# A change to a kernel

A Trainium2 kernel in Tile. Each change is traced through the code before it is run; then its result is given, and at the end why.

## The inputs

From the reference program:

~~~python
D_MODEL = 2048
BATCH = 1
SEQ = 256
DEPTH = 2
GRID_W = 64
CTX_LEN = 256
HEAD_DIM = 128
H_A = 4
WIN_H = 8
WIN_W = 16
H_B = 8
KV_B = 2
H_C = 4
DC = HEAD_DIM // 2
Q_BLOCK = 128
ROPE_THETA = 10000.0
EPS = 1e-6
A_W = H_A * HEAD_DIM
B_QW = H_B * HEAD_DIM
B_KW = KV_B * HEAD_DIM
C_W = H_C * HEAD_DIM
GATE_W = 3 * D_MODEL
SPLITS = (A_W, A_W, A_W, A_W, B_QW, B_KW, B_KW, B_QW, C_W, C_W, C_W, C_W, GATE_W)
N_IN = sum(SPLITS)
kernel_name = "hybrid_natten_gqa_diffattn_prefix_dit"
_drawn_inputs = setup_inputs
def setup_inputs(seed: int = 0) -> dict:
    key = jax.random.key(seed)
    ks = jax.random.split(key, 24)
    f32 = jnp.float32
    sd = D_MODEL ** -0.5
    def nrm(k, shape, s):
        return jax.random.normal(k, shape, f32) * s
    return {
        "x": nrm(ks[0], (BATCH, SEQ, D_MODEL), 1.0),
        "c": nrm(ks[1], (BATCH, D_MODEL), 1.0),
        "ctx": nrm(ks[2], (BATCH, CTX_LEN, D_MODEL), 1.0),
        "c_ctx": nrm(ks[3], (D_MODEL,), 1.0),
        "norm_w": 1.0 + nrm(ks[4], (DEPTH, D_MODEL), 0.02),
        "w_ada": nrm(ks[5], (DEPTH, D_MODEL, 3 * D_MODEL), 0.5 * sd),
        "b_ada": nrm(ks[6], (DEPTH, 3 * D_MODEL), 0.01),
        "w_in": nrm(ks[7], (DEPTH, D_MODEL, N_IN), sd),
        "b_gate": nrm(ks[8], (DEPTH, GATE_W), 0.01),
        "rpb": nrm(ks[9], (DEPTH, H_A, 2 * WIN_H - 1, 2 * WIN_W - 1), 0.02),
        "q_norm_w": 1.0 + nrm(ks[10], (DEPTH, HEAD_DIM), 0.02),
        "k_norm_w": 1.0 + nrm(ks[11], (DEPTH, HEAD_DIM), 0.02),
        "lam_q1": nrm(ks[12], (DEPTH, DC), 0.1),
        "lam_k1": nrm(ks[13], (DEPTH, DC), 0.1),
        "lam_q2": nrm(ks[14], (DEPTH, DC), 0.1),
        "lam_k2": nrm(ks[15], (DEPTH, DC), 0.1),
        "subln_w": 1.0 + nrm(ks[16], (DEPTH, HEAD_DIM), 0.02),
        "w_bo_a": nrm(ks[17], (DEPTH, A_W, D_MODEL), A_W ** -0.5),
        "w_bo_b": nrm(ks[18], (DEPTH, B_QW, D_MODEL), B_QW ** -0.5),
        "w_bo_c": nrm(ks[19], (DEPTH, C_W, D_MODEL), C_W ** -0.5),
        "w_out": nrm(ks[20], (DEPTH, D_MODEL, D_MODEL), sd),
        "final_norm_w": 1.0 + nrm(ks[21], (D_MODEL,), 0.02),
    }
def setup_inputs(seed=0):
    import zlib
    import numpy as np
    out = dict(_drawn_inputs(seed))
    spreads = {}
    factors = {'norm_w': 8.0,
     'b_ada': 8.0,
     'b_gate': 8.0,
     'rpb': 8.0,
     'q_norm_w': 8.0,
     'k_norm_w': 8.0,
     'lam_q1': 7.184,
     'lam_k1': 5.605,
     'lam_q2': 6.353,
     'lam_k2': 8.0,
     'subln_w': 8.0,
     'final_norm_w': 2.763}
    for name, (base, spread) in spreads.items():
        noise = np.random.default_rng([zlib.crc32(name.encode()), seed]).standard_normal(out[name].shape)
        drawn = base * np.exp(spread * noise) if base else spread * noise
        out[name] = __import__('jax').numpy.asarray(drawn.astype(out[name].dtype))
    for name, factor in factors.items():
        out[name] = (out[name] * factor).astype(out[name].dtype)
    return out
~~~

## The kernel

This version passes the check below. Parts that the changes do not touch are left out, as marked.

~~~python
import math
import numpy as np
import concourse.bacc as bacc
import concourse.bass as bass
import concourse.tile as tile
from concourse import mybir
from concourse.bass_utils import run_bass_kernel_spmd
from concourse.masks import make_identity
F32 = mybir.dt.float32
F32R = mybir.dt.float32r
AF = mybir.ActivationFunctionType
ALU = mybir.AluOpType
AX = mybir.AxisListType
P = 128
D = 2048
KT = D // P
T = 512
LAT = 256
DEPTH = 2
EPS = 1e-6
NEG = -1e30
GRID = 64
WIN_W = 16
AQ, AK, AV, AZ = 0, 512, 1024, 1536
BQ, BK, BV, BZ = 2048, 3072, 3328, 3584
CQ, CK, CV, CZ = 4608, 5120, 5632, 6144
GA, GB, GC = 6656, 8704, 10752
# ... lines 28 to 51 left out
JOBS = job_columns()
JOB_INDEX = {key: n for n, key in enumerate(JOBS)}
PARAM_COLS = {}
for _name, _width in (("norm_w", 16), ("b_ada", 48), ("b_gate", 48), ("q_norm", 1), ("k_norm", 1), ("subln", 1), ("final", 16)):
    PARAM_COLS[_name] = (sum(w for _, w in PARAM_COLS.values()), _width)
N_PARAM = sum(w for _, w in PARAM_COLS.values())
def rope_tables():
    pos = np.arange(LAT)
    row = (pos // GRID).astype(np.float32)
    col = (pos % GRID).astype(np.float32)
    def table(n):
        inv = np.float32(10000.0) ** (-np.arange(n, dtype=np.float32) / np.float32(n))
        ang = np.concatenate([row[:, None] * inv, col[:, None] * inv], axis=-1).astype(np.float32)
        return np.cos(ang).T.astype(np.float32), np.sin(ang).T.astype(np.float32)
# ... lines 66 to 73 left out
def window_mask():
    c = np.arange(GRID)
    start = np.clip(c - WIN_W // 2, 0, GRID - WIN_W)
    inside = (c[None] >= start[:, None]) & (c[None] < start[:, None] + WIN_W)
    m = np.where(inside, 0.0, NEG).astype(np.float32)
    return np.concatenate([m, m])
def pair_sum_selector():
    sel = np.zeros((P, 2), np.float32)
    for j in range(4):
        sel[32 * j, 0] = 1.0
        sel[32 * j + 1, 1] = 1.0
    return sel
class Stream:
    def __init__(self, free):
        self.clock = 0.0
        self.threads = []
        self.free = dict(free)
    def spawn(self, gen, delay=0.0):
        self.threads.append([self.clock + delay, None, gen])
    def ready(self, th):
        return th[1] is None or th[1]()
    def resume(self, th):
        try:
            got = next(th[2])
        except StopIteration:
            self.threads.remove(th)
            return
        delay, cond = got if isinstance(got, tuple) else (got, None)
        th[0], th[1] = self.clock + delay, cond
    def tick(self):
        for th in list(self.threads):
            if th[0] <= self.clock and self.ready(th):
                self.resume(th)
    def force(self, cond):
        while not cond():
            ready = [th for th in self.threads if self.ready(th)]
            assert ready, ("no thread can go on", self.free, [(t[2].__qualname__, t[2].gi_frame.f_lineno) for t in self.threads])
            th = min(ready, key=lambda t: t[0])
            self.clock = max(self.clock, th[0])
            self.resume(th)
    def need(self, **n):
        fits = lambda: all(self.free[k] >= v for k, v in n.items())
        while not fits():
            yield 0.0, fits
        self.take(**n)
    def take(self, **n):
        for k, v in n.items():
            self.free[k] -= v
            assert self.free[k] >= 0, k
    def give(self, **n):
        for k, v in n.items():
            self.free[k] += v
    def main_need(self, **n):
        self.force(lambda: all(self.free[k] >= v for k, v in n.items()))
        self.take(**n)
BUFS = {"v": 6, "qk": 6, "pt": 3, "p": 4, "n": 3, "e": 3, "f": 1}
BANKS = {"acc": 4, "s": 2, "t": 1, "o": 1}
AHEAD = 2
class Trunk:
    def __init__(self, tc, ins, out):
        self.tc, self.nc, self.i, self.out = tc, tc.nc, ins, out
        self.st = Stream({**BUFS, **BANKS, "x": 17, "norm": 1, "heads": 2})
    def open_pools(self, stack):
        tc = self.tc
        self.hp = stack.enter_context(tc.tile_pool(name="h", bufs=16))
        self.xp = stack.enter_context(tc.tile_pool(name="x", bufs=17))
        self.wp = stack.enter_context(tc.tile_pool(name="w", bufs=3))
        self.ap = stack.enter_context(tc.tile_pool(name="a", bufs=6))
        self.cp = stack.enter_context(tc.tile_pool(name="c", bufs=1))
        self.ps = stack.enter_context(tc.tile_pool(name="ps", bufs=1, space=bass.MemoryType.PSUM))
        self.dr = stack.enter_context(tc.tile_pool(name="dr", bufs=1, space=bass.MemoryType.DRAM))
        stack.enter_context(tc.manual_schedule())
    def buf(self, tag, name, shape=(P, T), dtype=F32):
        t = self.ap.tile(list(shape), dtype, tag=tag, bufs=BUFS[tag], name=name)
        return t
    def xt(self, name, dtype=F32):
        t = self.xp.tile([P, T], dtype, tag="x", name=name)
        return t
    def ht(self, name):
        t = self.hp.tile([P, 2, T], F32R, tag="h", name=name)
        return t
    def bank(self, name, tag="acc"):
        t = self.ps.tile([P, T], F32, tag=tag, bufs=BANKS[tag], name=name)
        return t
    def columns(self):
        t = self.ap.tile([P, 2], F32, tag="mz", bufs=6, name="mz")
        return t
    def split(self, hi, lo, src):
        self.nc.scalar.copy(hi, src)
        self.nc.vector.tensor_tensor(out=lo, in0=src, in1=hi.bitcast(F32), op=ALU.subtract)
    def mm(self, out, lhsT, rhs, start, stop):
        self.nc.tensor.matmul(out, lhsT=lhsT, rhs=rhs, start=start, stop=stop)
        n = rhs.shape[-1]
        if rhs.dtype == F32R:
            self.st.clock += max(213, 0.422 * n)
            if n == 256:
                self.st.clock -= 104
        else:
            self.st.clock += max(218, 1.68 * n)
    def mm_pairs(self, bank, steps, start, stop):
        for lh, _, r in steps:
            self.nc.tensor.matmul(bank.rearrange("p (a n) -> p a n", a=2), lhsT=lh, rhs=r, start=start, stop=False)
            self.st.clock += 216
            start = False
        yield
        for n, (_, ll, r) in enumerate(steps):
            self.mm(bank[:, LAT * n : LAT * n + LAT], ll, r[:, 0, :], False, stop and n == 1)
        yield
    def fold(self, bank, c0):
        t = self.buf("f", "fold", (P, LAT))
        o = LAT - c0
        self.nc.scalar.copy(t, bank[:, o : o + LAT])
        yield 700.0
        cs = slice(c0, c0 + LAT)
        self.nc.vector.tensor_tensor(out=bank[:, cs], in0=bank[:, cs], in1=t, op=ALU.add)
    def folded(self, bank, c0, then):
        yield from self.st.need(f=1)
        yield from self.fold(bank, c0)
        self.st.give(f=1)
        yield from then
    def mm3(self, out, lh, ll, rh, rl, start, stop):
        self.mm(out, lh, rh, start, False)
        self.mm(out, lh, rl, False, False)
        self.mm(out, ll, rh, False, stop)
    def load_block(self, c):
        c.raw = self.wp.tile(list(c.shape), F32, tag="raw", bufs=3, name="raw")
        self.nc.sync.dma_start(out=c.raw, in_=c.src)
        if c.pre is not None:
            c.pre()
    def split_high(self, c):
        c.w = self.wp.tile([P, 2] + list(c.shape[1:]), F32R, tag="wh", bufs=AHEAD + 1, name="wh")
        c.wh, c.wl = c.w[:, 0], c.w[:, 1]
        self.nc.scalar.copy(c.wh, c.raw)
    def split_low(self, c):
        self.nc.vector.tensor_tensor(out=c.wl, in0=c.raw, in1=c.wh.bitcast(F32), op=ALU.subtract)
    def stream(self, blocks):
        st = self.st
        n = len(blocks)
        done = {"load": 0, "high": 0, "low": 0}
        def upto(what, count):
            while done[what] < min(count, n):
                c = blocks[done[what]]
                done[what] += 1
                if what == "load":
                    self.load_block(c)
                elif what == "high":
                    upto("load", done[what])
                    self.split_high(c)
                else:
                    upto("high", done[what])
                    self.split_low(c)
        def cut(count, ahead=2):
            upto("low", count)
            upto("load", count + ahead)
        self.cut, self.cut_load = cut, lambda count: upto("load", count)
        self.start()
        for at, c in enumerate(blocks):
            c.n = at
            upto("low", at + 1)
            for step, _ in enumerate(c.body(c.w if c.both else c.wh, c.wl)):
                if not c.wave:
                    if step == 1:
                        upto("high", at + AHEAD + 1)
                    elif step == 4:
                        upto("low", at + AHEAD + 1)
                        upto("load", at + AHEAD + 4)
                st.tick()
        st.force(lambda: not st.threads)
    def constants(self):
        nc = self.nc
        c = self.cp
        self.ident = c.tile([P, P], F32, name="ident")
        make_identity(nc, self.ident)
        self.ones = c.tile([P, P], F32R, name="ones")
# ... lines 248 to 250 left out
        self.eps = c.tile([P, 1], F32, name="eps")
        nc.gpsimd.memset(self.eps, EPS)
        self.rope = c.tile([P, 4, LAT], F32, name="rope")
        self.mask = c.tile([P, GRID], F32, name="mask")
        self.sel = c.tile([P, 2], F32, name="sel")
        self.par = [c.tile([P, N_PARAM], F32, name=f"par{l}") for l in range(DEPTH)]
        self.one_b = c.tile([P, KT], F32, name="one_b")
        self.g = [c.tile([P, KT, 2], F32, name=f"g{l}") for l in range(DEPTH)]
        self.s = [c.tile([P, KT, 2], F32, name=f"s{l}") for l in range(DEPTH)]
        self.gate = [c.tile([P, KT, 2], F32, name=f"gate{l}") for l in range(DEPTH)]
        self.lam = [c.tile([P, 1], F32, name=f"lam{l}") for l in range(DEPTH)]
        self.part = c.tile([P, 64, 2, 2], F32, name="part")
    def par_col(self, l, name, n=0):
        at, _ = PARAM_COLS[name]
        return self.par[l][:, at + n : at + n + 1]
    def par_cols(self, l, name, a, b):
        at, _ = PARAM_COLS[name]
        return self.par[l][:, at + a : at + b]
    def scale_cols(self, l, name, f):
        cols = self.par_cols(l, name, 0, PARAM_COLS[name][1])
        self.nc.vector.tensor_scalar(out=cols, in0=cols, scalar1=f, scalar2=None, op0=ALU.mult)
    @staticmethod
    def lam_init(l):
        return 0.8 - 0.6 * math.exp(-0.3 * l)
    def late_constants(self):
# ... lines 276 to 281 left out
            yield 4000.0
            lv = self.buf("p", f"lv{l}", (P, 4, 64))
            lvs.append(lv)
            for j, n in enumerate(("lam_q1", "lam_k1", "lam_q2", "lam_k2")):
                nc.sync.dma_start(out=lv[:, j, :], in_=self.i[n][l : l + 1, :].to_broadcast([P, 64]))
        for l, lv in enumerate(lvs):
            yield 8000.0
            self.scale_cols(l, "b_gate", 0.5)
            self.scale_cols(l, "q_norm", P**-0.5)
            self.scale_cols(l, "subln", 0.5 * (1.0 - self.lam_init(l)))
            dots = self.cp.tile([P, 2], F32, name=f"ldot{l}")
            junk = self.buf("n", f"lj{l}", (P, 64))
            for j in range(2):
                nc.vector.scalar_tensor_tensor(out=junk, in0=lv[:, 2 * j, :], scalar=1.0, in1=lv[:, 2 * j + 1, :], op0=ALU.mult, op1=ALU.mult, accum_out=dots[:, j : j + 1])
            yield 3000.0
            ex = self.cp.tile([P, 2], F32, name=f"lexp{l}")
            nc.scalar.activation(ex, dots, AF.Exp)
            yield 3000.0
            nc.vector.tensor_tensor(out=self.lam[l], in0=ex[:, 0:1], in1=ex[:, 1:2], op=ALU.subtract)
            nc.vector.tensor_scalar(out=self.lam[l], in0=self.lam[l], scalar1=self.lam_init(l), scalar2=None, op0=ALU.add)
    def silu(self, out, x, th):
        nc = self.nc
        nc.scalar.activation(th, x, AF.Tanh, scale=0.5)
        nc.vector.tensor_scalar(out=th, in0=th, scalar1=0.5, scalar2=0.5, op0=ALU.mult, op1=ALU.add)
        nc.vector.tensor_tensor(out=out, in0=x, in1=th, op=ALU.mult)
    def silu_rows(self, vecs):
        nc = self.nc
        rows = {}
        for v in vecs:
            for half in range(2):
                r = rows[v, half] = self.buf("v", f"row{v}{half}", (P, 1024))
                nc.sync.dma_start(out=r, in_=self.i[("c_ctx", "c")[v]][0:1, 1024 * half : 1024 * half + 1024].to_broadcast([P, 1024]))
                yield 3000.0
        for r in rows.values():
            th = self.buf("qk", "rowt", (P, 1024))
            nc.scalar.activation(th, r, AF.Tanh, scale=0.5)
            yield 3000.0
            nc.vector.tensor_scalar(out=th, in0=th, scalar1=0.5, scalar2=0.5, op0=ALU.mult, op1=ALU.add)
            nc.vector.tensor_tensor(out=r, in0=r, in1=th, op=ALU.mult)
        return rows
    def ada_load(self, l, f, half):
        w = self.buf("qk", "wad", (P, 1024))
        self.nc.sync.dma_start(out=w, in_=self.i["w_ada_t"][l, f, half])
        return w
    def ada_dot(self, part, w, half, rows, vecs):
        for n, v in enumerate(vecs):
            junk = w if n == len(vecs) - 1 else self.buf("v", "junk", (P, 1024))
            self.nc.vector.scalar_tensor_tensor(out=junk, in0=w, scalar=1.0, in1=rows[v, half], op0=ALU.mult, op1=ALU.mult, accum_out=part[:, v, half : half + 1])
    def inv_sqrt_small(self, r, v):
        u = self.ap.tile([P, r.shape[-1]], F32, tag="ru", bufs=1, name="ru")
        for _ in self.inv_sqrt(r, v, u):
            pass
    def inv_sqrt(self, r, v, u):
        nc = self.nc
        I32 = mybir.dt.int32
        nc.vector.tensor_scalar(out=u.bitcast(I32), in0=v.bitcast(I32), scalar1=1, scalar2=None, op0=ALU.logical_shift_right)
        nc.vector.tensor_scalar(out=r.bitcast(I32), in0=u.bitcast(I32), scalar1=-1, scalar2=0x5F3759DF, op0=ALU.mult, op1=ALU.add)
        for _ in range(3):
            nc.vector.scalar_tensor_tensor(out=u, in0=r, scalar=-0.5, in1=r, op0=ALU.mult, op1=ALU.mult)
            nc.vector.tensor_tensor(out=u, in0=u, in1=v, op=ALU.mult)
            nc.vector.scalar_tensor_tensor(out=r, in0=u, scalar=1.5, in1=r, op0=ALU.add, op1=ALU.mult)
            yield
    def token_means(self, parts, tokens, tag):
        ms = self.bank("ms", tag)
        for t in tokens:
            for n, part in enumerate(parts):
                self.mm(ms[:, t : t + 1], part[:, P * t : P * t + P], self.ones[:, 0:1].bitcast(F32), n == 0, n == len(parts) - 1)
        return ms
    def mean_rows(self, sq, tag):
        parts = self.buf("n", "sqs", (P, 2, LAT), F32R)
        yield 600.0
        self.nc.scalar.copy(parts[:, 0], sq)
        yield 800.0
        self.nc.vector.tensor_tensor(out=parts[:, 1], in0=sq, in1=parts[:, 0].bitcast(F32), op=ALU.subtract)
        yield 800.0
        ms = self.bank("ms", tag)
        for n in range(2):
            self.mm(ms[:, :LAT], self.ones, parts[:, n], n == 0, n == 1)
        return ms
    def token_inverse(self, ms, tokens):
        n = slice(tokens[0], tokens[-1] + 1)
        v = self.ap.tile([P, 4], F32, tag="rv", bufs=1, name="rv")
        r = self.ap.tile([P, 4], F32, tag="rs", bufs=4, name="rs")
        for c, m in [(n, ms[:, n])] if not isinstance(ms, list) else [(slice(t, t + 1), ms[t][:, 0:1]) for t in tokens]:
            self.nc.vector.tensor_scalar(out=v[:, c], in0=m, scalar1=self.eps, scalar2=None, op0=ALU.add)
        self.inv_sqrt_small(r[:, n], v[:, n])
        return r
    def spread(self, r, tokens, tag):
        row = self.bank("row", tag)
        for t in tokens:
            self.mm(row[:, P * t : P * t + P], r[:, t : t + 1].to_broadcast([P, P]), self.ident, True, True)
        return row
    def token_rows(self, r, tokens, rstd, tag):
        row = self.spread(r, tokens, tag)
        cs = slice(P * tokens[0], P * tokens[-1] + P)
        self.nc.scalar.copy(rstd[:, cs], row[:, cs])
    def scale_x(self, kt, rstd, c0=0, c1=T):
        x = self.xs[kt][:, c0:c1]
        self.nc.vector.tensor_tensor(out=x, in0=x, in1=rstd[:, c0:c1], op=ALU.mult)
    def modulate(self, l, kt, c0=0, c1=T):
        nc = self.nc
        x = self.xs[kt]
        if c1 == T:
            self.h[kt] = self.ht(f"h{l}_{kt}")
        h = self.h[kt]
        hf = self.buf("e", "hf")
        for grp in range(c0 // LAT, c1 // LAT):
            cs = slice(LAT * grp, LAT * grp + LAT)
            nc.scalar.activation(hf[:, cs], x[:, cs], AF.Identity, bias=self.s[l][:, kt, grp : grp + 1], scale=self.g[l][:, kt, grp : grp + 1])
        nc.scalar.copy(h[:, 0, c0:c1], hf[:, c0:c1])
        self.hf[kt] = hf
    def modulate_low(self, kt, c0=0, c1=T):
        h = self.h[kt]
        self.nc.vector.tensor_tensor(out=h[:, 1, c0:c1], in0=self.hf[kt][:, c0:c1], in1=h[:, 0, c0:c1].bitcast(F32), op=ALU.subtract)
    def start(self):
# ... lines 397 to 417 left out
        sums = self.buf("n", "sums")
        def add(sq, first, last):
            for t in range(4):
                self.mm(ms[t][:, 0:1], sq[:, P * t : P * t + P], self.ones[:, 0:1].bitcast(F32), first, last)
        aside = (2, 5, 8)
        for kt in range(KT):
# ... lines 424 to 443 left out
    def load_mod(self):
        if self.mod_at < 4 * KT:
            kt, q = divmod(self.mod_at, 4)
            w = self.buf("qk" if self.mod_at % 2 else "v", "wss", (P, 4, 2 * P))
            self.nc.sync.dma_start(out=w, in_=self.i["w_mod"][kt, q])
            self.wss.append(w)
            self.mod_at += 1
    def ada_rows(self, kt, q):
        if kt >= KT:
            return
        if q == 0:
            self.rows = self.bank(f"ada{kt}", "t")
        w = self.wss.pop(0)
        for j in range(4):
            self.mm(self.rows[32 * j : 32 * j + 32, : 2 * P], self.sil[:, 4 * q + j, :], w[:, j, :], q == 0, q == 3)
        if q == 3:
            self.rowsb = self.buf("p", "rowsb", (P, 2 * P))
            self.nc.scalar.copy(self.rowsb, self.rows[:, : 2 * P])
    def ada_cols(self, kt):
        nc = self.nc
        col = self.bank(f"adac{kt}", "t")
        for j in range(2):
            self.mm(col[:, 2 * j : 2 * j + 2], self.rowsb[:, P * j : P * j + P], self.sel, True, True)
        nc.vector.tensor_scalar(out=self.g[0][:, kt, :], in0=col[:, 0:2], scalar1=self.one_b[:, kt : kt + 1], scalar2=self.par_col(0, "norm_w", kt), op0=ALU.add, op1=ALU.mult)
        nc.vector.tensor_scalar(out=self.s[0][:, kt, :], in0=col[:, 2:4], scalar1=self.par_col(0, "b_ada", kt), scalar2=None, op0=ALU.add)
    def wave_blocks(self, l):
        src = self.i["w_first"][l]
        st = self.st
        qs = slice(0, T) if l == 0 else slice(LAT, T)
        both = {}
        def rows(kt, j, wh, wl, cs=None):
            h, first, last = self.h[kt], kt == 0, kt == KT - 1
            if cs is None:
                cs = qs if j == 4 else slice(0, T)
            elif cs.start == 0:
                first = False
            c = slice(512 + P * (j - 4), 512 + P * (j - 3))
            self.mm3(self.wave[j][:, cs], wh[:, c], wl[:, c], h[:, 0, cs], h[:, 1, cs], first, last)
        def values(kt, tt, wh, wl):
            h, first, last = self.h[kt], kt == 0, kt == KT - 1
            t = slice(P * tt, P * tt + P)
            self.mm3(self.wave[tt], h[:, 0, t], h[:, 1, t], wh[:, 0:512], wl[:, 0:512], first, last)
        def between(kt, step):
            if l == 0:
# ... lines 488 to 513 left out
        def body(kt):
            def go(wh, wl):
                if kt == 0:
# ... lines 517 to 523 left out
                    else:
                        st.force(lambda: self.scaled[LAT])
                        self.cut(blocks[0].n + 3)
                if l == 1 and kt < 3:
                    both[kt] = wh, wl
                    for j in (4, 5, 6):
                        rows(kt, j, wh, wl, slice(LAT, T))
                        yield
                    for tt in (2, 3):
                        values(kt, tt, wh, wl)
                        yield
                    if kt == 2:
                        st.force(lambda: self.scaled[0])
                        for k in range(3):
                            for j in (5, 6):
                                rows(k, j, *both[k], slice(0, LAT))
                                yield
                            for tt in (0, 1):
# ... lines 542 to 548 left out
                if l == 0 and kt == 10:
                    st.spawn(self.late_constants())
                order = [(rows, 4), (rows, 5), (rows, 6)] + [(values, tt) for tt in range(4)]
                if kt == KT - 1:
                    order = order[3:4] + order[:3] + order[4:]
# ... lines 554 to 560 left out
        blocks = [Block(src[kt], (P, 896), body(kt)) for kt in range(KT)]
# ... lines 562 to 565 left out
        st = self.st
# ... lines 567 to 572 left out
            v["tiles"].append(self.buf("v", "v", (P, 1, 2, T), F32R))
# ... lines 574 to 590 left out
    def wave_value(self, acc, v, j):
        self.evac_split(acc, self.value_pair(v, j), (0, T))
        self.st.give(acc=1)
        v["done"] = len(v["tiles"]) == 4
        yield 0.0
    def value_pair(self, v, tt):
        per = 512 // v["width"]
        return v["tiles"][tt // per][:, tt % per]
    def job_blocks(self, key, l, cols, src, rhs, done):
        c0, c1 = cols
        box = {}
        def body(half):
            def go(wh, wl):
                if half == 0:
# ... lines 605 to 623 left out
    def in_blocks(self, l, key, cols, done):
        return self.job_blocks(key, l, cols, self.i["w_main"][l, JOB_INDEX[key]], lambda k: self.h[k], done)
# ... lines 626 to 649 left out
        blocks = [Block(src[n], (P, kk, width), body(n)) for n in range(nchunk)]
# ... lines 651 to 653 left out
    def evac_split(self, acc, dst, cols, scale=1.0):
        nc = self.nc
        c0, c1 = cols
        hi, lo = dst[:, 0, c0:c1], dst[:, 1, c0:c1]
        nc.scalar.activation(hi, acc[:, c0:c1], AF.Copy, scale=scale)
        nc.vector.scalar_tensor_tensor(out=lo, in0=acc[:, c0:c1], scalar=scale, in1=hi.bitcast(F32), op0=ALU.mult, op1=ALU.subtract)
    def new_values(self, width):
        return {"width": width, "tiles": [], "done": False, "heads": 0}
    def value(self, v, tt, part):
        per = 512 // v["width"]
        return v["tiles"][tt // per][:, tt % per, part, :]
# ... lines 665 to 670 left out
                v["tiles"].append(t)
# ... lines 672 to 679 left out
    def v_free(self, v):
        v["heads"] += 1
        if v["heads"] == (8 if v["width"] == 256 else 4):
            self.st.give(v=len(v["tiles"]))
    def rotate(self, x, t, table, half):
        nc = self.nc
        co, si = self.rope[:, table, :], self.rope[:, table + 1, :]
        for a in range(0, P, half):
            b = a + half if (a // half) % 2 == 0 else a - half
            nc.vector.tensor_tensor(out=t[b : b + half], in0=x[a : a + half], in1=si[a : a + half], op=ALU.mult)
            if a % 64:
                yield 500.0
        nc.vector.tensor_tensor(out=x, in0=x, in1=co, op=ALU.mult)
        nc.vector.tensor_tensor(out=x, in0=x, in1=t, op=ALU.add)
    def a_key(self, l, h, box):
        def done(acc):
            yield from self.st.need(qk=1)
            box["k"] = self.buf("qk", "ak", (P, 2, T), F32R)
            self.evac_split(acc, box["k"], (0, T))
            self.st.give(acc=1)
        return done
    def a_query(self, l, h, box, cols):
        def done(acc):
            yield from self.st.need(qk=1)
            q = self.buf("qk", "aq", (P, 2, T), F32R)
            self.evac_split(acc, q, cols, P**-0.5)
            self.st.give(acc=1)
            yield from self.st.need(e=1)
            self.bias[h] = self.bias_tile(l, h)
            self.start_head(l, "A", h, q, box.get("k", self.first_k), qk=2)
        return done
    def norm_rope(self, l, acc, cols, which, name, then):
        nc, st = self.nc, self.st
        c0, c1 = cols
        yield from st.need(norm=1)
        sq = self.buf("n", "bsq")
        nc.scalar.activation(sq[:, c0:c1], acc[:, c0:c1], AF.Square)
        x = self.buf("n", "bx")
        nc.scalar.mul(x[:, c0:c1], acc[:, c0:c1], self.par_col(l, which))
        st.give(acc=1)
        yield 1500.0
        yield from st.need(o=1)
        tokens = range(c0 // P, c1 // P)
        v = self.token_means([sq], tokens, "o")
        yield 1000.0
        r = self.token_inverse(v, tokens)
        yield 3500.0
        row = self.spread(r, tokens, "o")
        yield 1200.0
        nc.vector.tensor_tensor(out=x[:, c0:c1], in0=x[:, c0:c1], in1=row[:, c0:c1], op=ALU.mult)
        st.give(o=1)
        t = self.buf("n", "brot")
        yield from self.rotate(x[:, LAT:T], t[:, :LAT], 0, 64)
        yield from st.need(qk=1)
        yield 2500.0
        dst = self.buf("qk", name, (P, 2, T), F32R)
        nc.scalar.copy(dst[:, 0, c0:c1], x[:, c0:c1])
        yield 800.0
        nc.vector.tensor_tensor(out=dst[:, 1, c0:c1], in0=x[:, c0:c1], in1=dst[:, 0, c0:c1].bitcast(F32), op=ALU.subtract)
        st.give(norm=1)
        then(dst)
    def b_rope(self, l, acc, cols, then):
        nc, st = self.nc, self.st
        c0, c1 = cols
        yield from st.need(norm=1)
        sq = self.buf("n", "bsq")
        nc.scalar.activation(sq[:, c0:c1], acc[:, c0:c1], AF.Square)
        x = self.buf("n", "bx")
        nc.scalar.mul(x[:, c0:c1], acc[:, c0:c1], self.par_col(l, "q_norm"))
        st.give(acc=1)
        yield 1600.0
        yield from st.need(o=1)
        ms = self.token_means([sq], range(c0 // P, c1 // P), "o")
        yield 1500.0
        n = slice(c0 // P, c1 // P)
        rs = self.ap.tile([P, 4], F32, tag="rs", bufs=4, name="rs")
        v = self.ap.tile([P, 4], F32, tag="rv", bufs=1, name="rv")
# ... lines 757 to 760 left out
        st.give(o=1)
        yield from st.need(qk=1)
        dst = self.buf("qk", "bq", (P, 2, T), F32R)
        nc.scalar.copy(dst[:, 0, c0:c1], x[:, c0:c1])
        self.inv_sqrt_small(rs[:, n], v[:, n])
        nc.vector.tensor_tensor(out=dst[:, 1, c0:c1], in0=x[:, c0:c1], in1=dst[:, 0, c0:c1].bitcast(F32), op=ALU.subtract)
        st.give(norm=1)
        then(dst, rs)
    def c_rope(self, acc, cols, scale, then):
        c0, c1 = cols
        st = self.st
        yield from st.need(norm=1)
        x = self.buf("n", "cx")
        self.nc.scalar.activation(x[:, c0:c1], acc[:, c0:c1], AF.Copy, scale=scale)
        st.give(acc=1)
        yield 1000.0
        t = self.buf("n", "crot")
        yield from self.rotate(x[:, LAT:T], t[:, :LAT], 2, 32)
        yield from then(x)
        st.give(norm=1)
    def c_key(self, box):
        def then(x):
            yield from self.st.need(qk=1)
            k = self.buf("qk", "ck", (P, 2, T), F32R)
            self.nc.scalar.copy(k[:, 0, :], x)
            yield 700.0
            self.nc.vector.tensor_tensor(out=k[:, 1, :], in0=x, in1=k[:, 0, :].bitcast(F32), op=ALU.subtract)
            box["k"] = k
        return lambda acc: self.c_rope(acc, (0, T), 1.0, then)
    def c_query(self, l, h, box, cols):
        c0, c1 = cols
        def then(x):
            yield from self.st.need(qk=1)
            q = self.buf("qk", "cq", (P, 2, T), F32R)
            self.nc.scalar.copy(q[:, 0, c0:c1], x[:, c0:c1])
            yield 700.0
            self.nc.vector.tensor_tensor(out=q[:, 1, c0:c1], in0=x[:, c0:c1], in1=q[:, 0, c0:c1].bitcast(F32), op=ALU.subtract)
            self.start_head(l, "C", h, q, box["k"], qk=2)
        return lambda acc: self.c_rope(acc, cols, 0.125, then)
    def bias_tile(self, l, head):
        nc = self.nc
        rpb = self.i["rpb"]
        b = self.buf("e", f"bias{head}", (P, 2, 4, GRID))
        for t in range(2):
            for rr in range(2):
                at = (l * 4 + head) * GRID * 465 + (7 - (2 * t + rr)) * 31 + 15
                nc.sync.dma_start(out=b[64 * rr : 64 * rr + 64, t], in_=bass.AP(rpb.tensor, rpb.offset + at, [[464, GRID], [31, 4], [1, GRID]]))
        return b
    def mask_bias(self, b):
        for t in range(2):
            self.nc.vector.tensor_tensor(out=b[:, t], in0=b[:, t], in1=self.mask[:, None, :].to_broadcast([P, 4, GRID]), op=ALU.add)
    def start_head(self, l, kind, h, q, k, qk, rs=None):
        n = {"A": h, "B": 4 + h, "C": 12 + h}[kind]
        self.st.spawn(self.attend(l, kind, h, n, q, k, self.vals[kind], qk, rs), 4000.0)
    def attend(self, l, kind, h, n, q, k, v, qk, rs):
        nc, st = self.nc, self.st
        yield from st.need(heads=1, x=1)
        o = self.xt(f"o{l}_{n}")
        self.o[n] = o
# ... lines 820 to 824 left out
        groups = ((LAT, 4), (0, 2)) if l == 0 else ((LAT, 4),)
        box = {"left": len(groups)}
        for n_group, (c0, nkt) in enumerate(groups):
            st.spawn(self.group(l, kind, q, k, v, d0, o, bias, rs, c0, nkt, box), 2500.0 * n_group)
        yield 0.0, lambda: box["left"] == 0
        st.give(heads=1, qk=qk)
        if bias is not None:
            st.give(e=1)
        self.v_free(v)
    def group(self, l, kind, q, k, v, d0, o, bias, rs, c0, nkt, outer):
        nc, st = self.nc, self.st
        yield from st.need(pt=2 if nkt == 4 else 1)
        if nkt == 4:
            pth = self.buf("pt", "pth", (P, nkt, 256), F32R)
# ... lines 839 to 843 left out
        for t in range(2):
            st.spawn(self.unit(l, kind, q, k, c0, nkt, t, bias, rs, pth, ptl, box), 1200.0 * t)
        yield 0.0, lambda: box["left"] == 0
        yield 1800.0, lambda: v["done"]
        yield from st.need(o=1)
        op = self.bank("op", "o")
        for kt in range(nkt):
            vh, vl = self.value(v, kt, 0)[:, d0 : d0 + P], self.value(v, kt, 1)[:, d0 : d0 + P]
            self.mm3(op[:, :256], vh, vl, pth[:, kt, :], ptl[:, kt, :], kt == 0, kt == nkt - 1)
        st.give(pt=2 if nkt == 4 else 1)
# ... lines 854 to 858 left out
        else:
            yield from st.need(norm=1)
            sq = self.buf("n", "osq", (P, LAT))
            nc.scalar.activation(sq, op[:, :256], AF.Square)
# ... lines 863 to 874 left out
    def unit(self, l, kind, q, k, c0, nkt, t, bias, rs, pth, ptl, box):
        nc, st = self.nc, self.st
        nk = nkt * P
        qc = slice(c0 + P * t, c0 + P * t + P)
        maps = [slice(0, 64), slice(64, P)] if kind == "C" else [slice(0, P)]
        n = len(maps)
        yield from st.need(s=n, p=n)
        soft = []
        banks = [self.bank("s", "s") for _ in maps]
        for first, second in ((0, 0), (0, 1), (1, 0)):
            for s, m in zip(banks, maps):
                self.mm(s[:, :nk], q[m, first, qc], k[m, second, :nk], first + second == 0, first == 1)
        if n == 2:
            st.clock -= 3 * 0.422 * nk
# ... lines 889 to 904 left out
        st.give(s=n)
# ... lines 906 to 912 left out
            nc.vector.tensor_scalar(out=p1[:, :nk], in0=p1[:, :nk], scalar1=z1, scalar2=self.lam[l], op0=ALU.mult, op1=ALU.mult)
            nc.vector.scalar_tensor_tensor(out=p[:, :nk], in0=p[:, :nk], scalar=z, in1=p1[:, :nk], op0=ALU.mult, op1=ALU.subtract)
        yield 2600.0 if n == 1 else 3000.0
        yield from st.need(t=1)
        tp = self.bank("tp", "t")
        for kt in range(nkt):
            nc.tensor.transpose(tp[:, P * kt : P * kt + P], p[:, P * kt : P * kt + P], self.ident)
            st.clock += 108
        st.give(p=n)
        tpv = tp[:, :nk].rearrange("p (k q) -> p k q", q=P)
        hi, lo = pth[:, :, P * t : P * t + P], ptl[:, :, P * t : P * t + P]
        nc.scalar.copy(hi, tpv)
        yield 1200.0
        nc.vector.tensor_tensor(out=lo, in0=tpv, in1=hi.bitcast(F32), op=ALU.subtract)
        yield 1200.0
        st.give(t=1)
        box["left"] -= 1
    def gate_blocks(self, l, d, j):
        c0, c1 = (0, T) if l == 0 else (LAT, T)
        nc, st = self.nc, self.st
        def done(acc):
            yield from st.need(e=1)
            th = self.buf("e", "th")
            nc.scalar.activation(th[:, c0:c1], acc[:, c0:c1], AF.Tanh, bias=self.par_col(l, "b_gate", 16 * j + d), scale=0.5)
            yield 1500.0
            nc.sync.dma_start(out=self.spill[l][d, :, j, c0:c1], in_=th[:, c0:c1])
            st.give(acc=1)
            yield 1000.0
            st.give(e=1)
        return self.in_blocks(l, (("ga", "gb", "gc")[j], d), (c0, c1), done)
    def dots(self, todo, window, finish):
        st = self.st
        yield from st.need(v=5, qk=6)
        rows = yield from self.silu_rows(sorted({v for t in todo for v in t[3]}))
        halves = [(n, l, f, vecs, half) for n, l, f, vecs in todo for half in range(2)]
        loaded = []
        for at in range(len(halves)):
            while len(loaded) < min(at + 3, len(halves)):
                n, l, f, vecs, half = halves[len(loaded)]
                loaded.append(self.ada_load(l, f, half))
            n, l, f, vecs, half = halves[at]
            self.ada_dot(self.part[:, n], loaded[at], half, rows, vecs)
            loaded[at] = None
            yield window * len(vecs) / sum(len(h[3]) for h in halves)
        st.give(v=5, qk=6)
        finish()
    def both(self, c):
        return c[:, :, None].to_broadcast([P, KT, 2])
    def dots_first(self):
        nc, p = self.nc, self.part
        nc.vector.tensor_tensor(out=p[:, 0:48, :, 0], in0=p[:, 0:48, :, 0], in1=p[:, 0:48, :, 1], op=ALU.add)
        b0, b1 = self.par_cols(0, "b_ada", 0, 48), self.par_cols(1, "b_ada", 0, 48)
        for l, out, n, b, f in ((0, self.gate[0], 0, b0[:, 32:48], 0.5), (1, self.s[1], 16, b1[:, 0:16], None), (1, self.g[1], 32, b1[:, 16:32], 1.0)):
            nc.vector.tensor_tensor(out=out, in0=p[:, n : n + KT, :, 0], in1=self.both(b), op=ALU.add)
            if f is not None:
                nc.vector.tensor_scalar(out=out, in0=out, scalar1=f, scalar2=None, op0=ALU.mult if l == 0 else ALU.add)
        nc.vector.tensor_tensor(out=self.g[1], in0=self.g[1], in1=self.both(self.par_cols(1, "norm_w", 0, KT)), op=ALU.mult)
    def dots_second(self):
        nc, p, gate = self.nc, self.part, self.gate[1][:, :, 1]
        nc.vector.tensor_tensor(out=p[:, 48:64, 1, 0], in0=p[:, 48:64, 1, 0], in1=p[:, 48:64, 1, 1], op=ALU.add)
        nc.vector.tensor_tensor(out=gate, in0=p[:, 48:64, 1, 0], in1=self.par_cols(1, "b_ada", 32, 48), op=ALU.add)
        nc.vector.tensor_scalar(out=gate, in0=gate, scalar1=0.5, scalar2=None, op0=ALU.mult)
    def z_blocks(self, l, i):
        nc, st = self.nc, self.st
        c0, c1 = (0, T) if l == 0 else (LAT, T)
        def done(acc):
            yield 0.0, lambda: self.o[i] is not None
            yield from st.need(e=1, x=1)
            if l == 0 and i % 2 == 0:
                tag = "pt" if i < 4 else "v"
                yield from st.need(**{tag: 1})
                self.pair[i // 2] = self.buf(tag, f"ogl{l}_{i}", (P, 2, T), F32R)
            th = self.buf("e", "zt")
            th = th[:, c0:c1]
            nc.scalar.activation(th, acc[:, c0:c1], AF.Tanh, scale=0.5)
            yield 900.0
            nc.vector.scalar_tensor_tensor(out=th, in0=th, scalar=1.0, in1=acc[:, c0:c1], op0=ALU.add, op1=ALU.mult)
            st.give(acc=1)
            nc.vector.tensor_tensor(out=th, in0=th, in1=self.o[i][:, c0:c1], op=ALU.mult)
            hi = self.xt(f"ogh{l}_{i}", F32R)
            if l == 0:
                lo = self.pair[i // 2][:, i % 2, :]
                self.og[i] = (hi, lo)
            else:
                both = hi.rearrange("p (a n) -> p a n", a=2)
                hi, lo = both[:, 0], both[:, 1]
            nc.scalar.copy(hi, th)
            yield 1500.0 if i < KT - 1 else 500.0
            nc.vector.tensor_tensor(out=lo, in0=th, in1=hi.bitcast(F32), op=ALU.subtract)
            if l == 1:
                self.og[i] = both
            self.ready.add(i)
            st.give(e=1, x=1)
        return self.in_blocks(l, ("z", i), (c0, c1), done)
    def merge_blocks(self, l, d):
        nc, st = self.nc, self.st
        c0, c1 = (0, T) if l == 0 else (LAT, T)
        src = self.i["w_bo"][l, d]
        box = {}
        def pre():
            box["th"] = []
            for j in range(3):
                if j != 1:
                    w = self.buf("qk", "thl", (P, 2, T))
                    nc.sync.dma_start(out=w[:, : 2 - j // 2, c0:c1], in_=self.spill[l][d, :, j : j + 2 - j // 2, c0:c1])
                    box["th"] += [w[:, 0, c0:c1], w[:, 1, c0:c1]]
        def evac(j, acc):
            th = box["th"]
            nc.vector.scalar_tensor_tensor(out=th[j], in0=th[j], scalar=1.0, in1=acc[:, c0:c1], op0=ALU.add, op1=ALU.mult)
            st.give(acc=1)
            if j:
                nc.vector.tensor_tensor(out=th[0], in0=th[0], in1=th[j], op=ALU.add)
            if j == 2:
                y = self.ht(f"y{l}_{d}")
                nc.scalar.copy(y[:, 0, c0:c1], th[0])
                yield 800.0 if d < KT - 1 else 300.0
                nc.vector.tensor_tensor(out=y[:, 1, c0:c1], in0=th[0], in1=y[:, 0, c0:c1].bitcast(F32), op=ALU.subtract)
                self.y[d] = y
            yield 0.0
        bounds = (range(0, 4), range(4, 12), range(12, 16))
        def body(half):
            def go(wh, wl):
                for k in range(8 * half, 8 * half + 8, 1 if l == 0 else 2):
                    j = 0 if k < 4 else 1 if k < 12 else 2
                    b = bounds[j]
                    if k == b[0]:
                        st.main_need(acc=1)
                        box["acc"] = self.bank(f"bo{l}_{d}_{j}")
                    st.force(lambda: k in self.ready)
                    if l == 0:
                        self.mm3(box["acc"], wh[:, k % 8, :], wl[:, k % 8, :], *self.og[k], k == b[0], k == b[-1])
                        yield
                    else:
                        st.force(lambda: k + 1 in self.ready)
                        yield from self.mm_pairs(box["acc"], [(wh[:, (k + i) % 8, :], wl[:, (k + i) % 8, :], self.og[k + i]) for i in range(2)], k == b[0], k == b[-2])
                    if b[-1] in (k, k + 1 if l else k):
                        e = evac(j, box["acc"])
                        st.spawn(e if l == 0 else self.folded(box["acc"], LAT, e))
                if d == KT - 1 and half == 1:
                    st.give(x=16)
                    if l == 0:
                        st.give(v=6, pt=2)
            return go
        return [Block(src[half], (P, 8, P), body(half), pre if half == 0 else None) for half in range(2)]
    def project_blocks(self, l, d, c0, c1):
        nc, st = self.nc, self.st
        box = {}
        def pre():
            xo = self.buf("p", "xo")
            src = self.i["x_t"][d][:, c0:c1] if l == 0 else self.x1[d]
            nc.sync.dma_start(out=xo[:, c0:c1], in_=src)
            box["xo"] = xo
        def done(acc):
# ... lines 1066 to 1084 left out
            if d == KT - 1:
# ... lines 1086 to 1095 left out
                else:
# ... lines 1097 to 1099 left out
                    for k in range(3):
                        if c0:
                            yield 0.0, lambda: self.last_read >= k
                        self.modulate(1, k, c0, c1)
                        if c0:
# ... lines 1105 to 1113 left out
        def rhs(k):
            st.force(lambda: self.y[k] is not None)
            if l == 0 and d == KT - 1 and c0 == 0:
                self.last_read = k
            return self.y[k]
        blocks = self.job_blocks(("wo", d), l, (c0, c1), self.i["w_out"][l, d], rhs, done)
        blocks[0].pre = pre
        return blocks
    def reset(self, l):
        self.o, self.og, self.y, self.pair, self.ready = [None] * 16, [None] * 16, [None] * 16, [None] * 8, set()
    def layer_blocks(self, l):
        qcols = (0, T) if l == 0 else (LAT, T)
        gates = [(d, j) for d in range(KT) for j in range(3)]
        fill = {"A": 1, "B": 1, "C": 1} if l == 0 else {"A": 3, "B": 3, "C": 3}
        blocks = []
        def filler(kind):
            for _ in range(fill[kind]):
                blocks.extend(self.gate_blocks(l, *gates.pop(0)))
        blocks += self.wave_blocks(l)
        blocks[0].first = lambda: self.reset(l)
        for h in range(1, 4):
            filler("A")
            box = {}
            if h > 1:
                blocks += self.in_blocks(l, ("ak", h), (0, T), self.a_key(l, h, box))
            blocks += self.in_blocks(l, ("aq", h), qcols, self.a_query(l, h, box, qcols))
        filler("A")
        blocks += self.v_blocks(l, self.i["w_bv"][l], 4, 256)
        keys = [{}, {}]
        def b_key(g):
            def then(dst):
                keys[g]["k"] = dst
            return lambda acc: self.norm_rope(l, acc, (0, T), "k_norm", "bk", then)
        def b_query(h):
            def then(dst, rs):
                self.start_head(l, "B", h, dst, keys[h // 4]["k"], 2 if h % 4 == 3 else 1, rs)
            return lambda acc: self.b_rope(l, acc, qcols, then)
        for h in range(8):
            if h % 4 == 0:
                blocks += self.in_blocks(l, ("bk", h // 4), (0, T), b_key(h // 4))
            blocks += self.in_blocks(l, ("bq", h), qcols, b_query(h))
            filler("B")
        blocks += self.v_blocks(l, self.i["w_cv"][l], 8, 512)
        for h in range(4):
            box = {}
            blocks += self.in_blocks(l, ("ck", h), (0, T), self.c_key(box))
            blocks += self.in_blocks(l, ("cq", h), qcols, self.c_query(l, h, box, qcols))
            filler("C")
        n = len(blocks)
        for d, j in gates:
            blocks += self.gate_blocks(l, d, j)
        if l == 0:
            window = 10350.0 * (len(gates) + 2.5)
            todo = [(f, 0, 32 + f, (0, 1)) for f in range(KT)] + [(16 + f, 1, f, (0, 1)) for f in range(32)]
            blocks[n].first = lambda: self.st.spawn(self.dots(todo, window, self.dots_first))
        for i in range(16):
            blocks += self.z_blocks(l, i)
        for d in range(KT):
            blocks += self.merge_blocks(l, d)
        cut = KT - 2 if l == 0 else 0
        pieces = [(d, 0, T) for d in range(cut)] + [(d, LAT, T) for d in range(cut, KT)]
        if l == 0:
            pieces += [(d, 0, LAT) for d in range(cut, KT)]
        for d, c0, c1 in pieces:
            blocks += self.project_blocks(l, d, c0, c1)
            if l == 1 and d == 1:
                blocks[-4:] = [blocks[n] for n in (-4, -2, -3, -1)]
            if l == 0 and d == 0:
                late = [(48 + f, 1, 32 + f, (1,)) for f in range(KT)]
                blocks[-2].first = lambda: self.st.spawn(self.dots(late, 120000.0, self.dots_second))
        return blocks
    def run(self):
        nc = self.nc
        self.constants()
        self.h, self.hf = [None] * KT, [None] * KT
        self.vals, self.bias = {}, {}
        self.scaled = {0: False, LAT: False}
        self.last_read = -1
        self.x1 = self.dr.tile([KT, P, LAT], F32, name="x1")
        self.spill = [self.dr.tile([KT, P, 3, T], F32, name=f"spill{l}") for l in range(DEPTH)]
        self.stream(self.layer_blocks(0) + self.layer_blocks(1))
        at = 0
        for n in (1, 1, 2, 4, 4, 4):
            y = self.buf("v", "y", (P, 4, LAT))
            for j in range(n):
                nc.vector.tensor_tensor(out=y[:, j], in0=self.xs[at + j][:, LAT:T], in1=self.rstd[:, LAT:T], op=ALU.mult)
            nc.sync.dma_start(out=self.out[at : at + n].rearrange("k p t -> p k t"), in_=y[:, :n])
            at += n
class Block:
    def __init__(self, src, shape, go, pre=None):
        self.src, self.shape, self.go, self.pre, self.first, self.wave, self.both = src, shape, go, pre, None, False, False
    def body(self, wh, wl):
        if self.first is not None:
            self.first()
        yield from self.go(wh, wl)
def layouts(a):
    f = {}
    tok = np.concatenate([a["ctx"][0], a["x"][0]], axis=0)
    f["x_t"] = np.ascontiguousarray(tok.T).reshape(KT, P, T)
    f["c"] = np.ascontiguousarray(a["c"])
    f["c_ctx"] = np.ascontiguousarray(a["c_ctx"])[None]
    f["c_cols"] = np.ascontiguousarray(np.stack([a["c_ctx"].reshape(KT, P), a["c"][0].reshape(KT, P)], -1).transpose(1, 0, 2))
    w = a["w_in"]
    first = np.concatenate([w[:, :, AV : AV + 512], w[:, :, AQ : AQ + P], w[:, :, AK : AK + 2 * P]], axis=2)
    f["w_first"] = first.reshape(DEPTH, KT, P, 896)
    main = np.empty((DEPTH, len(JOBS), 2, P, 8, P), np.float32)
    for key, c in JOBS.items():
        main[:, JOB_INDEX[key]] = w[:, :, c : c + P].reshape(DEPTH, 2, 8, P, P).transpose(0, 1, 3, 2, 4)
# ... lines 1222 to 1224 left out
    def tiles(m):
        return np.ascontiguousarray(m.reshape(DEPTH, 2, 8, P, KT, P).transpose(0, 4, 1, 3, 2, 5))
# ... lines 1227 to 1243 left out
def kernel(**inputs):
# ... lines 1245 to 1247 left out
    ins = {n: nc.dram_tensor(n, v.shape, mybir.dt.from_np(v.dtype), kind="ExternalInput").ap() for n, v in arrays.items()}
    out = nc.dram_tensor("out", (KT, P, LAT), F32, kind="ExternalOutput").ap()
# ... lines 1250 to 1257 left out
~~~

## The check

Each version is built for the chip and then run in the instruction-level simulator with its race detector on. The run must end, and the outputs must be finite and agree with the reference within bounds. A version can fail by a data race, a semaphore race, a deadlock, NaN or inf, wrong values, a read of memory that it has not written, or a refusal by the build. The simulator fills memory that was never written with NaN and refuses most reads of bytes that still belong to an earlier tile. Tile gives a tile its slot at its first write; tiles of one tag take their slots in the order in which the code first writes them, while other ready work may be reordered; a deadlock over slots is found when the kernel is built.

## Change 1, to the kernel above

~~~diff
--- before.py
+++ after.py
@@ -309,7 +309,7 @@
         rows = {}
         for v in vecs:
             for half in range(2):
-                r = rows[v, half] = self.buf("v", f"row{v}{half}", (P, 1024))
+                r = rows[v, half] = self.buf("qk", f"row{v}{half}", (P, 1024))
                 nc.sync.dma_start(out=r, in_=self.i[("c_ctx", "c")[v]][0:1, 1024 * half : 1024 * half + 1024].to_broadcast([P, 1024]))
                 yield 3000.0
         for r in rows.values():
@@ -325,7 +325,7 @@
         return w
     def ada_dot(self, part, w, half, rows, vecs):
         for n, v in enumerate(vecs):
-            junk = w if n == len(vecs) - 1 else self.buf("v", "junk", (P, 1024))
+            junk = w if n == len(vecs) - 1 else self.buf("p", "junk", (P, 1024), mybir.dt.bfloat16)
             self.nc.vector.scalar_tensor_tensor(out=junk, in0=w, scalar=1.0, in1=rows[v, half], op0=ALU.mult, op1=ALU.mult, accum_out=part[:, v, half : half + 1])
     def inv_sqrt_small(self, r, v):
         u = self.ap.tile([P, r.shape[-1]], F32, tag="ru", bufs=1, name="ru")
@@ -940,21 +940,24 @@
             yield 1000.0
             st.give(e=1)
         return self.in_blocks(l, (("ga", "gb", "gc")[j], d), (c0, c1), done)
-    def dots(self, todo, window, finish):
+    def dots(self, todo, windows, finish):
         st = self.st
-        yield from st.need(v=5, qk=6)
+        yield from st.need(p=1, qk=6)
         rows = yield from self.silu_rows(sorted({v for t in todo for v in t[3]}))
         halves = [(n, l, f, vecs, half) for n, l, f, vecs in todo for half in range(2)]
         loaded = []
+        total, spent = sum(len(h[3]) for h in halves), 0
         for at in range(len(halves)):
-            while len(loaded) < min(at + 3, len(halves)):
+            while len(loaded) < min(at + 2, len(halves)):
                 n, l, f, vecs, half = halves[len(loaded)]
                 loaded.append(self.ada_load(l, f, half))
             n, l, f, vecs, half = halves[at]
             self.ada_dot(self.part[:, n], loaded[at], half, rows, vecs)
             loaded[at] = None
-            yield window * len(vecs) / sum(len(h[3]) for h in halves)
-        st.give(v=5, qk=6)
+            share, window = windows[0] if spent < windows[0][0] * total else windows[-1]
+            spent += len(vecs)
+            yield window * len(vecs) / (share * total)
+        st.give(p=1, qk=6)
         finish()
     def both(self, c):
         return c[:, :, None].to_broadcast([P, KT, 2])
@@ -1163,9 +1166,9 @@
         for d, j in gates:
             blocks += self.gate_blocks(l, d, j)
         if l == 0:
-            window = 10350.0 * (len(gates) + 2.5)
+            windows = ((0.78, 10350.0 * len(gates)), (0.22, 10900.0 * 11))
             todo = [(f, 0, 32 + f, (0, 1)) for f in range(KT)] + [(16 + f, 1, f, (0, 1)) for f in range(32)]
-            blocks[n].first = lambda: self.st.spawn(self.dots(todo, window, self.dots_first))
+            blocks[n].first = lambda: self.st.spawn(self.dots(todo, windows, self.dots_first))
         for i in range(16):
             blocks += self.z_blocks(l, i)
         for d in range(KT):
@@ -1180,7 +1183,7 @@
                 blocks[-4:] = [blocks[n] for n in (-4, -2, -3, -1)]
             if l == 0 and d == 0:
                 late = [(48 + f, 1, 32 + f, (1,)) for f in range(KT)]
-                blocks[-2].first = lambda: self.st.spawn(self.dots(late, 120000.0, self.dots_second))
+                blocks[-2].first = lambda: self.st.spawn(self.dots(late, ((1.0, 120000.0),), self.dots_second))
         return blocks
     def run(self):
         nc = self.nc
~~~

### Trace

1. The hunks in order.
 - `silu_rows`: the `row{v}{half}` tiles move from tag `v` (6 slots) to tag `qk` (6 slots), still (P, 1024) F32.
 - `ada_dot`: `junk` moves from `v` to `p` and becomes bfloat16.
 - `dots`: signature takes `windows`. The claim changes from `v=5, qk=6` to `p=1, qk=6`, look-ahead from `at + 3` to `at + 2`, and the pace is computed from a two-part table.
 - `layer_blocks`: the first `dots` gets `((0.78, 10350.0 * len(gates)), (0.22, 10900.0 * 11))`; the late one gets `((1.0, 120000.0),)`.

2. Is `junk` legal and does it fit? (P, 1024) bfloat16 is 2048 bytes per partition, equal to `buf`'s default (P, T) F32 of 2048 bytes, so tag `p` does not grow. The sum goes to `accum_out=part[...]`, which is F32 in `part`; the narrow output lies in SBUF, so the PSUM write rule does not apply. Nobody reads `junk`. Closed by those shapes.

3. Do the new `qk` tiles fit in size? (P, 1024) F32 is 4096 bytes, as is (P, 2, T) F32R. No growth.

4. Do the rows and `rowt` fit in 6 slots? With `vecs` (0, 1) there are 4 rows. Four `rowt` tiles pass through the remaining 2 slots, each released after its multiply. The third waits for the first's multiply, issued earlier on VectorE. This closes.

5. Look-ahead in the main loop. Trip at=0 loads w0 and w1 (slots 5 and 6), then dot 0 releases w0. Trip 1 loads w2 into w0's slot, and so on. At trip 95 nothing more is loaded. With 4 rows and 2 weights the six slots are exactly full, so the loop alone closes, provided that nobody else writes a `qk` tile meanwhile.

6. Pace arithmetic. There are 48 entries with two vecs and two halves: 96 trips, total 192. `spent < 0.78 * 192 = 149.76` holds for spent 0 to 148, 75 trips, each `331200 * 2 / 149.76` = 4423 ns with 32 gates left (48 less 4 + 8 + 4). The other 21 trips are `119900 * 2 / 42.24` = 5677 ns. `windows[-1]` serves a one-entry table too, and with share 1.0 the late run gets 120000 in all. No index or division fault.

7. Who else writes `qk` without a claim? `merge_blocks.pre` does: `w = self.buf("qk", "thl", (P, 2, T))` for j = 0 and 2, two tiles per d, with no `need`. It is called by `load_block`, ahead of the body. Does `dots` end before the first such call? Formerly the window ended 2.5 blocks into z and the long-lived rows lay in `v`, so `qk` held only short-lived weights.

8. Timing. The first merge block is 64 + 32 blocks after `blocks[n]`. `upto("load", at + AHEAD + 4)` reaches at + 6 blocks, so its load is traced at z block 27 of 32, step 4. A z or gate job is 16 steps of 3 matmuls of 216 ns, about 10371 ns (`job_blocks` is partly left out; one yield per k is taken from its printed counterpart in `merge_blocks`). That puts the `thl` loads near 332 + 140 + 3 = 475 us after `dots` is spawned, with little more from other threads' matmuls.

9. Against this, `dots`. `silu_rows` yields 8 times 3000, rounded up to ticks of 648: about 26 us. Threads restart from the clock at resume, so 4423 becomes 7 ticks, 4537 ns, times 75 = 340 us; 5677 becomes 9 ticks, 5834 ns, times 21 = 122 us. Dot 93 then comes at about 471 us and dot 95 at 483 us, even if the claim on `qk` is met at once.

10. Is it met at once? `need(p=1, qk=6)` waits until every C head gives its `qk=2`. Only one filler gate, about 10.4 us, lies between the last `cq` job and `blocks[n]`. That head needs `c_rope` (1000, two yields of 500, 700), `start_head` 4000, a second group at +2500, a second unit at +1200, 3000 before the transposes, 1200 twice and 1800. The sum passes 15 us before the left-out part of `unit` and before the wait for `s=2`, which lets one C unit at a time hold the banks. So the start slips, roughly by 5 to 20 us, and several dots remain when `thl` is traced.

11. Follow that overlap. Say dot a is traced and w(a+1) is loaded when `pre` runs. The slots hold 4 rows, w(a) and w(a+1). `thl` 0 takes w(a)'s slot; `thl` 1 waits for dot a+1. The next trip issues the load of w(a+2), then dot a+1. Dot a+1 needs only w(a+1), so `thl` 1 gets its slot. w(a+2) is now next in tag order, and the slots hold 4 rows and 2 `thl` tiles.

12. What frees a slot for w(a+2)? The rows are still read by later dots (`in1=rows[v, half]`). The `thl` tiles end with `evac` of merge d = 0, whose VectorE instructions are traced after the z blocks still outstanding. Dot a+2 is traced about 5.8 us after dot a+1, before that evac if it falls in z 14 or 15. The VectorE queue is strict FIFO, as the Trainium skill's TensorE page states, and the code opens `manual_schedule`. Dot a+2 waits for w(a+2), w(a+2) waits for the evac, and the evac stands behind dot a+2: a cycle.

13. Could the end of the rows rescue it? With the start not delayed, only w95 would be loaded after `thl`. Its predecessor dot 94 is the last reader of both half-0 rows, so w95 could take a row's slot. That escape covers just the last trip. A delay of about one trip leaves w94 needing a slot while all four rows are live. The margin thus rests on a few microseconds of a scheduling clock.

14. The other users. Z pairs take `v` under `need`; `dots` no longer holds any, so they go sooner. The late `dots` has `vecs` (1,): 2 rows and 2 weights in `qk`, no `junk`, and the merges' `thl` tiles belong to earlier code. `xo` in tag `p` takes a slot with no claim but `junk` is not used there. These places close.

15. Weighing. Values, dtypes and sizes hold. The one serious fault is rows living in `qk` while the window now stretches to the unclaimed `thl` loads. By the printed delays the overlap is met, and the build would find the slot cycle; uncertainty remains from the hidden yields of `job_blocks` and `unit`. The expectation is a deadlock over `qk`.

Verdict before the run: it deadlocks (chance of passing: 42 in 100).

### Result

The version deadlocked.

~~~text
DeadlockException: Deadlock detected!
Tile wad_9802 (needed by I-9803, InstDMACopy from kernel.py::324) is waiting for a slot of tag 'qk' of pool 'a' (bufs=6); all of that tag's slots are held by row00_6671, row01_6692, row10_6711, row11_6734, thl_9775, thl_9777.
If the tiles on a line above must be live at the same time, raise bufs= for their tag or give some of them another tag.
  line 1253, in kernel: with tile.TileContext(nc) as tc, ExitStack() as stack:
~~~

## Trying a fix

Steps 7, 11 and 12 found it: wad_9802, needed by I-9803, is the next weight; the six qk slots (bufs=6) are held by row00_6671, row01_6692, row10_6711, row11_6734 and the unclaimed thl_9775 and thl_9777. The first merge load must wait until `dots` has been traced whole.

~~~diff
--- before.py
+++ after.py
@@ -971,4 +971,5 @@
                 nc.vector.tensor_scalar(out=out, in0=out, scalar1=f, scalar2=None, op0=ALU.mult if l == 0 else ALU.add)
         nc.vector.tensor_tensor(out=self.g[1], in0=self.g[1], in1=self.both(self.par_cols(1, "norm_w", 0, KT)), op=ALU.mult)
+        self.summed = True
     def dots_second(self):
         nc, p, gate = self.nc, self.part, self.gate[1][:, :, 1]
@@ -1014,4 +1015,6 @@
         box = {}
         def pre():
+            if l == 0 and d == 0:
+                st.force(lambda: self.summed)
             box["th"] = []
             for j in range(3):
@@ -1193,4 +1196,5 @@
         self.scaled = {0: False, LAT: False}
         self.last_read = -1
+        self.summed = False
         self.x1 = self.dr.tile([KT, P, LAT], F32, name="x1")
         self.spill = [self.dr.tile([KT, P, 3, T], F32, name=f"spill{l}") for l in range(DEPTH)]
~~~

`force` runs the remaining trips and `dots_first` before the first `thl` is written, so every row, weight and dot precedes it and their slots come free from earlier work. `dots` waits only on time once its claim is met, so `force` can end. It moves the clock ahead and brings other threads' work forward. The remaining risks are a hidden claim in the left-out lines and bfloat16 `junk` beside the F32 sum; both seem small. Chance of passing: 84 in 100.

The patched version passed the check.

The run confirms that waiting for `dots` before the first `thl` removes the deadlock; the patched version was not run on a chip. The patch cures the fault and keeps the change's tags, claims and windows. It gives up the pacing of trips still due. "must wait until `dots` has been traced whole" is too strong: the last weight load suffices. The other `thl` writes stay unclaimed, layer 1's included.

## Why change 1 failed

A tag's slot is held until the tile's last access, read or write, claimed or not; the message shows the rows and the unclaimed `thl` tiles holding theirs. Before the change the rows and `junk` lay in `v`, leaving `qk` to `wad` and `rowt`, and the claim `v=5, qk=6` was paced by `10350.0 * (len(gates) + 2.5)`, about 357 us, against the roughly 475 us of step 8.

On a chip. The build stops while the instructions are being ordered, so no program exists and nothing reaches a chip.

The trace in hindsight. Steps 7 and 11 to 13 decided it, and the message shows step 11's six holders. It settles the doubt of steps 8 to 10, that the overlap is met; the clock sums there rested on left-out lines of `job_blocks` and `unit`, and the size of the delay stays a guess. Step 12's cycle through `evac` is likely, the message naming only the slot holders. Two slips change nothing in the verdict. Step 7 says "2.5 blocks into z", but `10350.0` is the time of one job, and step 8 counts two blocks to a job, so the old window, by its length alone and before the start-up and rounding that step 9 counts, reached 2.5 jobs, or five blocks. Step 14 says that z pairs take `v`, but the pairs with `i < 4` take `pt`.

To carry over. When long-lived tiles move to another tag, list every writer of that tag, including prefetch hooks that claim nothing from the bookkeeping, and check, for each that can be issued while loads that need the remaining slots are still to come and the moved tiles are still to be read, that its tiles come free without waiting for those loads or for work queued behind them.
